# A change to a kernel

A Trainium2 kernel in Tile. Each change is traced through the code before it is run; then its result is given, and at the end why.

## The inputs

From the reference program:

~~~python
D_MODEL = 2048
BATCH = 1
SEQ = 128
DEPTH = 2
DEC_BATCH = 1
DEC_SEQ = 128
PAST_LEN = 128
GRID_W = 64
HEAD_DIM = 128
NA_HEADS = 4
GQA_Q_HEADS = 8
GQA_KV_HEADS = 2
GQA_GROUP = GQA_Q_HEADS // GQA_KV_HEADS
DIFF_HEADS = 4
DIFF_QK_DIM = HEAD_DIM // 2
NA_KH = 8
NA_KW = 16
NA_QC = NA_KW
NA_CB = 2 * NA_KW
Q_BLOCK = 128
D_FF = 4 * D_MODEL
ROPE_THETA = 10000.0
EPS = 1e-6
N_MOD = 6
NEG_BIG = -1e30
NA_W = NA_HEADS * HEAD_DIM
GQA_QW = GQA_Q_HEADS * HEAD_DIM
GQA_KVW = GQA_KV_HEADS * HEAD_DIM
DIFF_W = DIFF_HEADS * HEAD_DIM
D_IN = 3 * NA_W + GQA_QW + 2 * GQA_KVW + 3 * DIFF_W
D_MIX = NA_W + GQA_QW + DIFF_W
IN_SPLITS = (NA_W, 2 * NA_W, 3 * NA_W,
             3 * NA_W + GQA_QW,
             3 * NA_W + GQA_QW + GQA_KVW,
             3 * NA_W + GQA_QW + 2 * GQA_KVW,
             3 * NA_W + GQA_QW + 2 * GQA_KVW + DIFF_W,
             3 * NA_W + GQA_QW + 2 * GQA_KVW + 2 * DIFF_W)
kernel_name = "hybrid_diffusion_prefix_trunk_step"
~~~

The reference program's inputs, by name, type and shape:

~~~text
x_prompt: float32 [1, 128, 2048]
x_sample: float32 [1, 128, 2048]
c: float32 [1, 2048]
cache_na_k: float32 [1, 2, 128, 4, 128]
cache_na_v: float32 [1, 2, 128, 4, 128]
cache_gqa_k: float32 [1, 2, 128, 2, 128]
cache_gqa_v: float32 [1, 2, 128, 2, 128]
cache_diff_k: float32 [1, 2, 128, 4, 128]
cache_diff_v: float32 [1, 2, 128, 4, 128]
c_ctx: float32 [2048]
w_ada: float32 [2, 2048, 12288]
b_ada: float32 [2, 12288]
norm_g: float32 [2, 4, 2048]
w_in: float32 [2, 2048, 4608]
w_out: float32 [2, 2048, 2048]
na_rpb: float32 [2, 4, 15, 31]
gqa_q_g: float32 [2, 128]
gqa_k_g: float32 [2, 128]
diff_lam: float32 [2, 4, 64]
diff_g: float32 [2, 128]
w_up: float32 [2, 2048, 8192]
w_down: float32 [2, 8192, 2048]
~~~

## The kernel

This version passes the check below. Parts that the changes do not touch are left out, as marked.

~~~python
import math
from contextlib import ExitStack
import numpy as np
import concourse.bass as bass
import concourse.tile as tile
from concourse import mybir
from concourse._compat import with_exitstack
F32 = mybir.dt.float32
F32R = mybir.dt.float32r
BF16 = mybir.dt.bfloat16
AF = mybir.ActivationFunctionType
ALU = mybir.AluOpType
AX = mybir.AxisListType
PSUM = bass.MemoryType.PSUM
DRAM = bass.MemoryType.DRAM
L = 2
D = 2048
P = 128
KT = D // P
EPS = 1e-6
NEG = -1e30
NRAW = 5
NW = 3
NTMP = 3
NB = 4
NB0, TAIL = 0, 3
DV0, DV1, NDV = 10, 112, 3
NACC = 4
N3, N2 = 8, 16
C_ID, C_SEL, C_GC, C_GS, C_DC, C_DS, C_MK, C_LO, C_SV, C_END = 0, 128, 160, 288, 416, 480, 544, 608, 609, 865
def _consts():
    c = np.zeros((P, C_END), np.float32)
    c[:, C_ID:C_ID + P] = np.eye(P, dtype=np.float32)
    for g in range(4):
        for v in range(2):
            c[32 * g + v, C_SEL + v] = c[32 * g + v, C_SEL + 2 + v] = 1.0
            for r in (v, 2 + v):
                c[32 * g + r, C_SV + P * v:C_SV + P * (v + 1)] = 1.0
            c[32 * g + 2 + v, C_LO] = -1.0
    t = np.arange(P)
    for half, co, so in ((32, C_GC, C_GS), (16, C_DC, C_DS)):
        inv = (np.float32(10000.0) ** (-np.arange(half, dtype=np.float32) / np.float32(half))).astype(np.float32)
        for ab, pos in enumerate((t // 64, t % 64)):
            ang = (pos.astype(np.float32)[:, None] * inv[None, :]).astype(np.float32)
            cs, sn = np.cos(ang).astype(np.float32), np.sin(ang).astype(np.float32)
            o = 2 * half * ab
            c[:, co + o:co + o + half] = cs
            c[:, co + o + half:co + o + 2 * half] = cs
            c[:, so + o:so + o + half] = -sn
            c[:, so + o + half:so + o + 2 * half] = sn
    qc = (t % 64)[:, None]
    kc = np.arange(64)[None, :]
    ws = np.clip(qc - 8, 0, 48)
    c[:, C_MK:C_MK + 64] = np.where((kc >= ws) & (kc < ws + 16), np.float32(0.0), np.float32(NEG))
    return c
@with_exitstack
def trunk(ctx: ExitStack, tc: tile.TileContext, I, O):
    nc = tc.nc
    pe, act, dve, pool = nc.tensor, nc.scalar, nc.vector, nc.gpsimd
    const = ctx.enter_context(tc.tile_pool(name="const", bufs=1))
    wp = ctx.enter_context(tc.tile_pool(name="wp", bufs=1))
    sp = ctx.enter_context(tc.tile_pool(name="sp", bufs=1))
    ps = ctx.enter_context(tc.tile_pool(name="ps", bufs=1, space=PSUM))
    dp = ctx.enter_context(tc.tile_pool(name="dp", bufs=1, space=DRAM))
    def sb(shape, tag, bufs=1, dt=F32):
        return sp.tile(shape, dt, tag=tag, bufs=bufs, name=tag)
    def psm():
        return ps.tile([P, 512], F32, tag="m", bufs=7 - NACC, name="m")
    cs = const.tile([P, C_SV], F32, name="cs")
    ident = cs[:, C_ID:C_ID + P]
    sv = const.tile([P, 2 * P], F32R, name="sv")
    x = [None, None]
    xd = [I["xp"], I["xs"]]
    sT = const.tile([P, KT, 32], F32, name="sT")
    baT = const.tile([P, L, 96], F32, name="baT")
    ngT = const.tile([P, L, 4, KT], F32, name="ngT")
    hf = const.tile([P, 8], F32, name="hf")
    mods = [[const.tile([P, KT, 2], F32, name=f"mod{l}_{i}") for i in range(4)] for l in range(L)]
    biasB = const.tile([P, 4, P], F32, name="biasB")
    bcs = const.tile([P, 3, P], F32, name="bcs")
    lam = const.tile([P, 1], F32, name="lam")
    ssA = [const.tile([P, 2, 4], F32, name=f"ssA{i}") for i in range(2)]
    st1 = const.tile([P, 8], F32, name="st1")
    def rstd(out, ss, n, width):
        dve.tensor_scalar(out, ss, 1.0 / n, EPS, ALU.mult, ALU.add)
        pool.tensor_tensor(out, out, hf[:, 0:width], ALU.pow)
    def tr(out, in_):
        pe.transpose(out, in_, ident)
    def startup():
# ... lines 90 to 92 left out
        svf = sb([P, 512], "tmp", NTMP)
# ... lines 94 to 102 left out
    def ada_mm(l, sec, blk, kq, raw):
        if kq == 0:
            ada_live["ps"] = ps.tile([P, 512], F32, tag="ada", bufs=1, name="ada")
        pa = ada_live["ps"]
        for g in range(4):
            pe.matmul(pa[32 * g:32 * g + 32, :], sT[:, 4 * kq + g, :], raw[:, g * 512:(g + 1) * 512],
                      start=(kq == 0), stop=(kq == 3), tile_position=(0, 32 * g))
        if kq == 3:
            pt = sb([P, 512], "pt")
            act.activation(pt, pa, AF.Copy)
            fast.append(ada_post(l, sec, blk, pt))
    gcs = {}
    def ada_post(l, sec, blk, pt):
        if sec in (2, 5):
            w = 0 if sec == 2 else 1
            if blk == 0:
                gb = sb([P, 512], "gb")
                gg = sb([P, 512], "gg")
                nc.sync.dma_start(gb, I["gb"][l, w])
                nc.sync.dma_start(gg, I["gg"][l, w])
                gcs[(l, w)] = (sb([P, 512], "gc", dt=F32R), gb, gg)
            gc, gb, gg = gcs[(l, w)]
            yield
            m = psm()
            r = slice(32 * blk, 32 * blk + 32)
            pe.matmul(m[r, :], cs[:, C_SEL:C_SEL + 32], pt, start=True, stop=True, tile_position=(0, 32 * blk))
            yield
            t, h = sb([P, 512], "tmp", NTMP), sb([P, 512], "tmp", NTMP, F32R)
            dve.tensor_tensor(t[r, :], m[r, :], gb[r, :], ALU.add)
            dve.tensor_tensor(t[r, :], t[r, :], gg[r, :], ALU.mult)
            act.activation(h[r, :], t[r, :], AF.Copy)
            dve.scalar_tensor_tensor(gc[r, :], h[r, :].bitcast(F32), cs[r, C_LO:C_LO + 1], t[r, :], ALU.mult, ALU.add)
        else:
            yield
            m = psm()
            for j in range(4):
                tr(m[:, j * P:(j + 1) * P], pt[:, j * P:(j + 1) * P])
            yield
            red = st1[:, 0:8].rearrange("p (j v) -> p j v", v=2)
            dve.tensor_reduce(red, m.rearrange("p (j g c) -> p j c g", g=4, c=32)[:, :, 0:2, :], AX.X, ALU.add)
            mod_fin(l, sec, blk, red)
    def mod_fin(l, sec, blk, red):
        w = 0 if sec < 3 else 1
        is_sc = sec in (1, 4)
        dst = mods[l][2 * w + (0 if is_sc else 1)]
        k0 = 4 * blk
        for v in range(2):
            b = baT[:, l, 16 * sec + k0:16 * sec + k0 + 4]
            o = dst[:, k0:k0 + 4, v]
            if is_sc:
                dve.scalar_tensor_tensor(o, red[:, :, v], 1.0, b, ALU.add, ALU.add)
                dve.tensor_tensor(o, o, ngT[:, l, 2 * w, k0:k0 + 4], ALU.mult)
            else:
                dve.tensor_tensor(o, red[:, :, v], b, ALU.add)
    sB = [None, None]
    dv_live = {}
    def load_sb():
        for v in range(2):
            sB[v] = sb([P, D], "stg", 4)
            nc.sync.dma_start(sB[v], I["crow"][v:v + 1, :].to_broadcast([P, D]))
        for v in range(2):
            act.activation(sB[v], sB[v], AF.Silu)
    def dv_mul(l, sec, blk, j, raw, release):
        if j == 0:
            dv_live["a"] = sb([P, 4, 2, 2], "aacc", 2)
        a = dv_live["a"]
        for v in range(2):
            for h in range(2):
                c = slice(h * 1024, (h + 1) * 1024)
                o = raw[:, c] if v else sb([P, 1024], "tmp", NTMP, BF16)
                dve.scalar_tensor_tensor(o, raw[:, c], 1.0, sB[v][:, c], ALU.mult, ALU.mult,
                                         accum_out=a[:, j, v, h:h + 1])
                if v and h:
                    release()
                yield
        if j == 3:
            red = st1[:, 0:8].rearrange("p (j v) -> p j v", v=2)
            dve.tensor_reduce(red, a, AX.X, ALU.add)
            if sec in (2, 5):
                yield from gate_fin(l, sec, blk, red)
            else:
                mod_fin(l, sec, blk, red)
    def gate_fin(l, sec, blk, red):
        w = 0 if sec == 2 else 1
        gt = sb([P, 4, 32], "ck")
        dve.memset(gt, 0.0)
        k0 = 4 * blk
        for v in range(2):
            dve.tensor_tensor(gt[:, :, v], red[:, :, v], baT[:, l, 16 * sec + k0:16 * sec + k0 + 4], ALU.add)
            dve.tensor_tensor(gt[:, :, v], gt[:, :, v], ngT[:, l, 2 * w + 1, k0:k0 + 4], ALU.mult)
        dve.tensor_copy(gt[:, :, 2:4], gt[:, :, 0:2])
        if blk == 0:
            gcs[(l, w)] = (sb([P, 512], "gc", dt=F32R),)
        gc = gcs[(l, w)][0]
        yield
        m = psm()
        r = slice(32 * blk, 32 * blk + 32)
        for j in range(4):
            pe.matmul(m[r, j * P:(j + 1) * P], gt[:, j, :], ident, start=True, stop=True,
                      tile_position=(0, 32 * blk))
        yield
        h = sb([P, 512], "tmp", NTMP, F32R)
        act.activation(h[r, :], m[r, :], AF.Copy)
        dve.scalar_tensor_tensor(gc[r, :], h[r, :].bitcast(F32), cs[r, C_LO:C_LO + 1], m[r, :], ALU.mult, ALU.add)
    XT = [None] * 4
    xr = [None, None]
    nt = [None]
    def new_xt():
        for f in range(4):
            XT[f] = sb([P, 4, 2, 256], f"XT{f}", dt=F32R)
    def make_xt(l, w, f):
        scl, sh = mods[l][2 * w], mods[l][2 * w + 1]
        c = slice(512 * f, 512 * f + 512)
        for s in range(2):
            r = xr[s][:, s:s + 1]
            xn, t = nt[0][:, 2 * s], nt[0][:, 2 * s + 1]
            if s == 0:
                dve.tensor_scalar(xn, x[s][:, c], r, None, ALU.mult)
            else:
                act.activation(xn, x[s][:, c], AF.Copy, scale=r)
            m = psm()
            for j in range(4):
                k = 4 * f + j
                tr(m[:, j * P:(j + 1) * P], xn[:, j * P:(j + 1) * P])
            step = 2 if f == 0 else 4
            for j in range(4):
                k = 4 * f + j
                jc = slice(j * P, (j + 1) * P)
                if s == 0:
                    dve.tensor_scalar(t[:, jc], m[:, jc], scl[:, k, s:s + 1], sh[:, k, s:s + 1], ALU.mult, ALU.add)
                else:
                    act.activation(t[:, jc], m[:, jc], AF.Identity, bias=sh[:, k, s:s + 1], scale=scl[:, k, s:s + 1])
                if (j + 1) % step == 0:
                    j0 = j + 1 - step
                    tv = t[:, j0 * P:(j + 1) * P].rearrange("p (j q) -> p j q", j=step)
                    hi = XT[f][:, j0:j + 1, 0, s * P:(s + 1) * P]
                    act.activation(hi, tv, AF.Copy)
                    dve.tensor_tensor(XT[f][:, j0:j + 1, 1, s * P:(s + 1) * P], tv, hi.bitcast(F32), ALU.subtract)
    def pre_norm_first():
        nt[0] = sb([P, 4, 512], "big", 5)
        for s in range(2):
            x[s] = sb([P, D], "big", 5)
            nc.sync.dma_start(x[s], xd[s])
        for s in range(2):
            r = st2()
            ss2 = st2()
            for n in range(4):
                j = sb([P, 512], "tmp", NTMP)
                act.activation(j, x[s][:, 512 * n:512 * n + 512], AF.Square, accum_out=ss2[:, n:n + 1])
            dve.tensor_reduce(r[:, s:s + 1], ss2[:, 0:4], AX.X, ALU.add)
            rstd(r[:, s:s + 1], r[:, s:s + 1], D, 1)
            xr[s] = r
    def st2():
        return sb([P, 8], "st2", 8)
    def gate_bc(l, w, s, n):
        m = psm()
        gc = gcs[(l, w)][0]
        r = slice(32 * n, 32 * n + 32)
        pe.matmul(m, sv[r, P * s:P * (s + 1)], gc[r, :], start=True, stop=True,
                  tile_position=(32 * n, 0))
        return m
    def store_x():
        for s in range(2):
            xd[s] = dp.tile([P, D], F32, tag="xd", bufs=4, name="xd")
            nc.sync.dma_start(xd[s], x[s])
    def load_x():
        for s in range(2):
            x[s] = sb([P, D], "stg", 4)
            nc.sync.dma_start(x[s], xd[s])
    def residual(rows, ss, last):
        if not last:
            nt[0] = sb([P, 4, 512], "big", 5)
        for s in range(2):
            r = st2()
            dve.tensor_reduce(r[:, 0:1], ss[:, s, :], AX.X, ALU.add)
            rstd(r[:, 0:1], r[:, 0:1], D, 1)
            ss2 = st2()
            for n in range(4):
                c = slice(n * 512, (n + 1) * 512)
                dve.scalar_tensor_tensor(x[s][:, c], rows[s][:, c], r[:, 0:1], x[s][:, c], ALU.mult, ALU.add)
                if last:
                    nc.sync.dma_start(O["yp" if s == 0 else "ys"][:, c], x[s][:, c])
                else:
                    act.activation(rows[s][:, c], x[s][:, c], AF.Square, accum_out=ss2[:, n:n + 1])
            if not last:
                xr[s] = st2()
                dve.tensor_reduce(xr[s][:, s:s + 1], ss2[:, 0:4], AX.X, ALU.add)
                rstd(xr[s][:, s:s + 1], xr[s][:, s:s + 1], D, 1)
    class Group:
        def __init__(self, ntile, nk, lhs, done, seg=None):
            self.n, self.nk, self.lhs, self.done = ntile, nk, lhs, done
            self.seg = nk if seg is None else seg
            self.acc = None
            self.cnt = 0
        def run(self, steps):
            if self.acc is None:
                self.acc = [[ps.tile([P, 512], F32, tag="acc", bufs=NACC, name="acc") for _ in range(self.n)]
                            for _ in range(2)]
            q, i0 = divmod(self.cnt, self.seg)
            end = i0 + len(steps) == self.seg
            for s in range(2):
                for n in range(self.n):
                    a = self.acc[s][n]
                    for i, (kt, wh, wl) in enumerate(steps):
                        first, last = i0 + i == 0, i0 + i == self.seg - 1
                        c = slice(n * 512, (n + 1) * 512)
                        xh, xl = self.lhs(kt, s, 0), self.lhs(kt, s, 1)
                        pe.matmul(a, xh, wh[:, c], start=first, stop=False)
                        pe.matmul(a, xh, wl[:, c], start=False, stop=False)
                        pe.matmul(a, xl, wh[:, c], start=False, stop=last)
                    if end:
                        self.done(s, n, a, q)
            self.cnt += len(steps)
            if end:
                self.acc = None
        def left(self):
            return self.seg - self.cnt % self.seg
    class UpGroup:
        def __init__(self, done):
            self.done = done
            self.acc = None
            self.cnt = 0
        n = 1
        def run(self, steps):
            if self.acc is None:
                self.acc = [ps.tile([P, 512], F32, tag="acc", bufs=NACC, name="acc") for _ in range(2)]
            end = self.cnt + len(steps) == KT
            for f in range(4):
                a = self.acc[f // 2][:, f % 2 * 256:f % 2 * 256 + 256]
                c = slice(f * P, (f + 1) * P)
                for i, (kt, wh, wl) in enumerate(steps):
                    first = f % 2 == 0 and self.cnt + i == 0
                    last = f % 2 == 1 and self.cnt + i == KT - 1
                    xh, xl = XT[kt // 4][:, kt % 4, 0, :], XT[kt // 4][:, kt % 4, 1, :]
                    pe.matmul(a, wh[:, c], xh, start=first, stop=False)
                    pe.matmul(a, wh[:, c], xl, start=False, stop=False)
                    pe.matmul(a, wl[:, c], xh, start=False, stop=last)
                if end and f % 2:
                    self.done(f // 2, self.acc[f // 2])
            self.cnt += len(steps)
        def left(self):
            return KT - self.cnt
    def lhs_of(tiles, base=0):
        def f(kt, s, p):
            k = kt - base
            return tiles[k // 4][:, k % 4, p, s * P:(s + 1) * P]
# ... lines 349 to 353 left out
        t = sb([P, 512], "tmp", NTMP)
        u = sb([P, 512], "tmp", NTMP)
# ... lines 356 to 368 left out
            j = sb([P, 512], "tmp", NTMP)
# ... lines 370 to 386 left out
        act.activation(dst, mv, AF.Copy, scale=1.0 if scale is None else scale)
    def load_cache(nm, l, w):
        t = sb([P, 512], "ck" if nm.endswith("k") else "cv")
# ... lines 390 to 399 left out
        wk = sb([P, 2, 4, 256], "big", 5)
# ... lines 401 to 453 left out
        ck = load_cache("c_gqa_k", l, 256)
        cv = load_cache("c_gqa_v", l, 256)
# ... lines 456 to 483 left out
        ck = load_cache("c_na_k", l, 512)
        cv = load_cache("c_na_v", l, 512)
# ... lines 486 to 509 left out
    def diff(l, stq, stkv, oT):
        ck = load_cache("c_diff_k", l, 512)
        cv = load_cache("c_diff_v", l, 512)
# ... lines 513 to 526 left out
        for s in range(2):
# ... lines 528 to 531 left out
            wk = sb([P, 2, 4, 256], "big", 5)
# ... lines 533 to 585 left out
            o = sb([P, 512], "tmp", NTMP)
# ... lines 587 to 590 left out
            o = sb([P, 512], "tmp", NTMP)
# ... lines 592 to 596 left out
            for h in range(4):
                tr(m[:, h * P:(h + 1) * P], o[:, h * P:(h + 1) * P])
            yield
            split_out(oT[3], s, m)
    def layer_consts(l):
        li = 0.8 - 0.6 * math.exp(-0.3 * l)
        for i, nm in enumerate(("qg", "kg", "dg")):
            nc.sync.dma_start(bcs[:, i, :], I[nm][l:l + 1, :].to_broadcast([P, P]))
        dve.tensor_scalar(bcs[:, 2, :], bcs[:, 2, :], 1.0 - li, None, ALU.mult)
        tg = ("big", 5) if l == 0 else ("stg", 4)
        lf = sb([P, 512], *tg)
        nc.sync.dma_start(lf[:, 0:256], I["lam"][l:l + 1, :].to_broadcast([P, 256]))
        lv = lf[:, 0:256].rearrange("p (a b d) -> p a b d", a=2, b=2)
        pv = lf[:, 256:384].rearrange("p (a d) -> p a d", a=2)
        dve.tensor_tensor(pv, lv[:, :, 0, :], lv[:, :, 1, :], ALU.mult)
        r = st2()
        dve.tensor_reduce(r[:, 0:2], pv, AX.X, ALU.add)
        act.activation(r[:, 0:2], r[:, 0:2], AF.Exp)
        dve.tensor_tensor(lam, r[:, 0:1], r[:, 1:2], ALU.subtract)
        dve.tensor_scalar(lam, lam, li, None, ALU.add)
        rz = lf[0:12, 384:511]
        dve.memset(rz, 0.0)
        nc.sync.dma_start(rz[:, 48:79], I["rpb"][l])
        sc = dp.tile([12, 64, 127], F32, tag="rpbz", bufs=1, name="rpbz")
        nc.sync.dma_start(sc, rz.unsqueeze(1).to_broadcast([12, 64, 127]))
        for rq in range(2):
            for rk in range(2):
                row = rk - rq + 1
                b0 = sc[row:row + 1, 0, 63:127]
                src = bass.AP(tensor=b0.tensor, offset=b0.offset, ap=[[126, 64], [3 * 64 * 127, 4], [1, 64]])
                nc.sync.dma_start(biasB[rq * 64:(rq + 1) * 64, :, rk * 64:(rk + 1) * 64], src)
        bv = biasB.rearrange("p h (r c) -> p (h r) c", r=2)
        dve.tensor_tensor(bv, bv, cs[:, C_MK:C_MK + 64].unsqueeze(1).to_broadcast([P, 8, 64]), ALU.add)
    items = []
    fast, slow, dvq = [], [], []
    def step_list(lst, n):
        for _ in range(n):
            if not lst:
                return
            try:
                next(lst[0])
            except StopIteration:
                lst.pop(0)
    def drain(g):
        while g in slow or g in fast:
            step_list(fast, 1)
            step_list(slow, 1)
    def call(fn):
        items.append(("call", fn))
    def ada_items(l, secblks):
        return [("ada", I["w_ada"][l, sec * 4 + blk, kq], (l, sec, blk, kq)) for sec, blk in secblks for kq in range(4)]
    def dv_items(l, w):
        blocks = modblocks(0) + modblocks(1) + gateblocks(1)
        return [("dv", I["w_adaT"][blocks.index(b), j], (l, *b, j)) for b in w for j in range(4)]
    def modblocks(w):
        return [(3 * w + i, f) for f in range(4) for i in range(2)]
    def gateblocks(w):
        return [(3 * w + 2, b) for b in range(4)]
    def ahead(ada):
        held = []
        def load():
            for i, it in enumerate(ada):
                t = sb([P, 2048], f"XT{i}")
                nc.sync.dma_start(t, it[1])
                held.append(t)
        def use():
            for t, it in zip(held, ada):
                ada_mm(*it[2], t)
                step_list(fast, 1)
        return load, use
    def weave(trunk_items, fill, tail=0):
        nf = len(fill) - tail
        nt = sum(1 for i in trunk_items if i[0] == "t")
        t = used = 0
        for it in trunk_items:
            items.append(it)
            if it[0] == "t":
                t += 1
                while used < nf and used * nt < t * nf:
                    items.append(fill[used])
                    used += 1
        items.extend(fill[used:])
    def tchunks(src, base, n, grp, kts_of, pre=None):
        out = []
        for c in range(n):
            kts = kts_of(c)
            h = len(kts) // 2
            out.append(("t", src[base + c], grp, (kts[:h], kts[h:]), pre if pre is None else pre(kts)))
        return out
    for l in range(L):
        S = {}
        def stg_done(key, ntile, after=None, S=S, nseg=4 if l == 0 else 1):
            def f(s, n, a, q):
                if key not in S:
                    S[key] = sb([P, 2, ntile, 512], "stg", 4)
                o = S[key][:, s, n, :]
                if q == 0:
                    act.activation(o, a, AF.Copy)
                else:
                    dve.tensor_tensor(o, o, a, ALU.add)
                if s == 1 and n == ntile - 1 and q == nseg - 1 and after is not None:
                    after()
            return f
# ... lines 700 to 713 left out
        wi = I["w_in"][l]
        call(new_xt)
        call(begin)
        after = {"34": None, "56": start_gqa, "78": start_diff, "01": None}
        gr = [Group(2, KT, xl, stg_done(key, 2, after[key]), 4 if l == 0 else None) for key in after]
        cG = [tchunks(wi, 8 * i, 8, g, k2) for i, g in enumerate(gr)]
        g2 = Group(1, KT, xl, stg_done("2", 1, start_na, nseg=1))
        c2 = tchunks(wi, 32, 4, g2, k4)
        mb = modblocks(1)[NDV + 1:] if l else modblocks(1)
        fill = ada_items(l, gateblocks(0) + mb)
        if l == 0:
            items.insert(0, ("call", startup))
            a0 = ada_items(l, [(0, 0), (1, 0)])
            items.extend(a0[:3])
            call(pre_norm_first)
            items.extend(a0[3:])
            for f in range(4):
                call(lambda f=f: (drain_fast(), make_xt(0, 0, f)))
                ch = [c for cg in cG for c in cg[2 * f:2 * f + 2]]
                if f == 1:
                    call(lambda l=l: layer_consts(l))
                if f < 3:
                    weave(ch, ada_items(l, [(0, f + 1), (1, f + 1)]))
                else:
                    weave(ch, fill[:N3])
            weave(c2, fill[N3:N2])
            rest, fill = [], fill[N2:]
        else:
            for f in range(4):
                call(lambda f=f: make_xt(1, 0, f))
            cG[0].insert(3, ("call", store_x))
            rest = [c for cg in cG for c in cg] + c2
        def o_lhs(S=S):
            return lambda kt, s, p: S["oT"][kt // 4][:, kt % 4, p, s * P:(s + 1) * P]
        def need(kts, S=S):
            g = "g_na" if kts[0] < 4 else ("g_gqa" if kts[0] < 12 else "g_diff")
            return lambda: drain(S[g])
        def wout_done(nh, S=S, l=l):
            def f(s, n, a, _):
                drain_fast()
                if "rows" not in S:
                    S["rows"] = [sb([P, D], "stg", 4) for _ in range(2)]
                nt = 2 * nh + n
                c = slice(nt * 512, (nt + 1) * 512)
                j = sb([P, 512], "tmp", NTMP)
                act.activation(j, a, AF.Square, accum_out=ssA[0][:, s, nt:nt + 1])
                m = gate_bc(l, 0, s, nt)
                act.activation(S["rows"][s][:, c], a, AF.Copy)
                dve.tensor_tensor(S["rows"][s][:, c], S["rows"][s][:, c], m, ALU.mult)
                if (nt, s) == (1, 1):
                    load_x()
            return f
        ko = lambda c: [(2 * c + 4) % KT, (2 * c + 5) % KT]
        pre, fill = fill[-4:], fill[:-4]
        load, use = ahead(pre)
        for nh in range(2):
            rest += tchunks(I["w_out"][l], 8 * nh, 8, Group(2, KT, o_lhs(), wout_done(nh)), ko, need)
            if nh == 0:
                rest.append(("call", load))
        weave(rest, fill, TAIL)
        def after_attn(S=S, l=l, use=use):
            use()
            drain_fast()
            new_xt()
            residual(S["rows"], ssA[0], False)
        call(after_attn)
        for f in range(4):
            call(lambda f=f, l=l: make_xt(l, 1, f))
        fill = ada_items(l, gateblocks(1))
        if l + 1 < L:
            items.extend(fill[:NB0])
            fill = fill[NB0:]
        M = {"a": [None] * 16}
        def up_done(g, M=M):
            def f(i, a):
                if i == 0:
                    M["a"][g] = sb([P, 4, 2, 256], "big", 5, F32R)
                A = M["a"][g]
                t = sb([P, 512], "tmp", NTMP)
                act.activation(t, a, AF.Relu)
                act.activation(t, t, AF.Square)
                hi = A[:, 2 * i:2 * i + 2, 0, :]
                tv = t.rearrange("p (f q) -> p f q", f=2)
                act.activation(hi, tv, AF.Copy)
                dve.tensor_tensor(A[:, 2 * i:2 * i + 2, 1, :], tv, hi.bitcast(F32), ALU.subtract)
            return f
        def down_done(q, nh, M=M, l=l):
            def f(s, n, a, _):
                if "rows" not in M:
                    M["rows"] = [sb([P, D], "stg", 4) for _ in range(2)]
                nt = 2 * nh + n
                c = slice(nt * 512, (nt + 1) * 512)
                rw = M["rows"][s]
                if q == 0:
                    act.activation(rw[:, c], a, AF.Copy)
                else:
                    dve.tensor_tensor(rw[:, c], rw[:, c], a, ALU.add)
                if (q, nt, s) == (3, 1, 1):
                    load_x()
                if q == 3:
                    drain_fast()
                    j = sb([P, 512], "tmp", NTMP)
                    act.activation(j, rw[:, c], AF.Square, accum_out=ssA[1][:, s, nt:nt + 1])
                    m = gate_bc(l, 1, s, nt)
                    dve.tensor_tensor(rw[:, c], rw[:, c], m, ALU.mult)
            return f
        if l + 1 < L:
            load, use = ahead(ada_items(1, modblocks(1)[NDV:NDV + 1]))
        rest = []
        for q in range(4):
            for g in range(4):
                rest += tchunks(I["w_up"][l], 4 * (4 * q + g), 4, UpGroup(up_done(4 * q + g)), k4)
                if q == g == 0:
                    rest.insert(3, ("call", store_x))
            for nh in range(2):
                al = lambda kt, s, p, M=M, q=q: M["a"][4 * q + kt // 4][:, kt % 4, p, s * P:(s + 1) * P]
                rest += tchunks(I["w_down"][l], 16 * q + 8 * nh, 8, Group(2, KT, al, down_done(q, nh)), k2)
            if q == 3 and l + 1 < L:
                rest.insert(-8, ("call", load))
        if l + 1 < L:
            dv = dv_items(l + 1, modblocks(0) + modblocks(1)[:NDV])
            n, d = len(fill), len(dv)
            fill = [x for i in range(d) for x in dv[i:i + 1] + fill[i * n // d:(i + 1) * n // d]]
            rest.insert(DV0 - 4, ("call", load_sb))
            weave(rest[:DV0], [])
            weave(rest[DV0:DV1], fill)
            call(lambda: drain_dv())
            call(lambda l=l: layer_consts(l + 1))
            items.extend(rest[DV1:])
        else:
            rest.insert(DV0 - 4, ("call", load_sb))
            weave(rest[:DV0], [])
            weave(rest[DV0:DV1], dv_items(l, gateblocks(1)))
            call(lambda: drain_dv())
            items.extend(rest[DV1:])
        def after_mlp(M=M, l=l, use=use):
            if l + 1 < L:
                use()
            drain_fast()
            residual(M["rows"], ssA[1], l == L - 1)
        call(after_mlp)
    def drain_dv():
        while dvq:
            step_list(dvq, 1)
    def drain_fast():
        while fast:
            step_list(fast, 1)
    chunks = [it for it in items if it[0] != "call"]
    raws = {}
    state = {"dma": 0, "live": 0, "split": 0}
    subs = [(i, j) for i, it in enumerate(chunks) if it[0] == "t" for j in range(2)]
    sub_no = {}
    for k, v in enumerate(subs):
        sub_no[v] = k
    splits = {}
    def issue():
        while state["dma"] < len(chunks) and state["live"] < NRAW:
            i = state["dma"]
            r = wp.tile([P, 2048], F32, tag="raw", bufs=NRAW, name="raw")
            nc.sync.dma_start(r, chunks[i][1])
            raws[i] = r
            state["dma"] += 1
            state["live"] += 1
    def split_to(k):
        while state["split"] <= min(k, len(subs) - 1):
# ... lines 879 to 882 left out
            wh = wp.tile([P, 1024], F32R, tag="wh", bufs=NW, name="wh")
            wl = wp.tile([P, 1024], F32R, tag="wl", bufs=NW, name="wl")
# ... lines 885 to 893 left out
    for it in items:
# ... lines 895 to 898 left out
        if it[0] == "ada":
            l, sec, blk, kq = it[2]
            r = raws.pop(ci)
            ada_mm(l, sec, blk, kq, r)
            state["live"] -= 1
            issue()
            step_list(fast, 1)
        elif it[0] == "dv":
            def release():
                state["live"] -= 1
                issue()
            dvq.append(dv_mul(*it[2], raws.pop(ci), release))
        else:
            if it[4] is not None:
                it[4]()
            g, ksub = it[2], it[3]
            w = 512 * g.n
            whole = g.left() == 2 * len(ksub[0])
            steps = []
            for j in range(2):
                split_to(sub_no[(ci, j)] + NW - 1)
                wh, wl = splits.pop((ci, j))
                steps += [(kt, wh[:, i * w:(i + 1) * w], wl[:, i * w:(i + 1) * w]) for i, kt in enumerate(ksub[j])]
                if not whole:
                    g.run(steps)
                    steps = []
                elif j == 1:
                    g.run(steps)
                step_list(fast, 1)
                step_list(slow, 2)
                step_list(dvq, 1 + (len(dvq) > 1))
        ci += 1
    drain_fast()
def _f(a):
    return np.ascontiguousarray(a)
def _layout(v):
    g = {}
    g["consts"] = _consts()
    g["xp"] = _f(v["x_prompt"].reshape(P, D))
    g["xs"] = _f(v["x_sample"].reshape(P, D))
    g["cT"] = _f(np.stack([v["c_ctx"].reshape(KT, P).T, v["c"].reshape(KT, P).T], 1))
    ba, ng = v["b_ada"], v["norm_g"]
    g["baT"] = _f(ba.reshape(L, 96, P).transpose(2, 0, 1))
    g["ngT"] = _f(ng.reshape(L, 4, KT, P).transpose(3, 0, 1, 2))
    gb = np.zeros((L, 2, 4, 32, 512), np.float32)
    gg = np.zeros((L, 2, 4, 32, 512), np.float32)
    for w in range(2):
        for r in range(4):
            gb[:, w, :, r] = ba.reshape(L, 6, 4, 512)[:, 2 + 3 * w]
            gg[:, w, :, r] = ng.reshape(L, 4, 4, 512)[:, 1 + 2 * w]
    g["gb"], g["gg"] = gb.reshape(L, 2, P, 512), gg.reshape(L, 2, P, 512)
    g["qg"], g["kg"], g["dg"] = _f(v["gqa_q_g"]), _f(v["gqa_k_g"]), _f(v["diff_g"])
    g["lam"] = _f(v["diff_lam"].reshape(L, 256))
    g["rpb"] = _f(v["na_rpb"][:, :, 6:9, :].reshape(L, 12, 31))
    for a, b in (("c_na_k", "cache_na_k"), ("c_na_v", "cache_na_v"), ("c_gqa_k", "cache_gqa_k"),
                 ("c_gqa_v", "cache_gqa_v"), ("c_diff_k", "cache_diff_k"), ("c_diff_v", "cache_diff_v")):
        g[a] = _f(v[b].reshape(L, P, -1))
    def tiles(w, kt):
        l, k, n = w.shape
        return w.reshape(l, k // (P * kt), kt, P, n).transpose(0, 1, 3, 2, 4).reshape(l, k // (P * kt), P, kt * n)
    wa = v["w_ada"].reshape(L, 4, 4, P, 24, 512).transpose(0, 4, 1, 3, 2, 5)
    g["w_ada"] = _f(wa.reshape(L, 24, 4, P, 2048))
    wt = v["w_ada"][1].reshape(D, 2, 3, 4, 4, P).transpose(1, 3, 2, 4, 5, 0)
    g["w_adaT"] = _f(np.concatenate([wt[:, :, :2].reshape(16, 4, P, D), wt[1, :, 2].reshape(4, 4, P, D)]))
    g["crow"] = _f(np.stack([v["c_ctx"].reshape(D), v["c"].reshape(D)]))
    wi = v["w_in"]
    g["w_in"] = _f(np.concatenate(
        [tiles(wi[:, :, o:o + 1024], 2) for o in (1536, 2560, 3584, 0)] + [tiles(wi[:, :, 1024:1536], 4)], 1))
    wo = np.concatenate([v["w_out"][:, 512:], v["w_out"][:, :512]], 1)
    g["w_out"] = _f(np.concatenate([tiles(wo[:, :, o:o + 1024], 2) for o in (0, 1024)], 1))
    g["w_up"] = _f(np.concatenate([tiles(v["w_up"][:, :, o:o + 512], 4) for o in range(0, 8192, 512)], 1))
    g["w_down"] = _f(np.concatenate(
        [tiles(v["w_down"][:, k:k + 2048, o:o + 1024], 2) for k in range(0, 8192, 2048) for o in (0, 1024)], 1))
    return g
_OUTS = {"yp": (P, D), "ys": (P, D), "nk": (L, P, 512), "nv": (L, P, 512), "gk": (L, P, 256), "gv": (L, P, 256),
         "dk": (L, P, 512), "dv": (L, P, 512)}
def build(tc, I, O):
    trunk(tc, I, O)
def kernel(**inputs):
    import concourse.bacc as bacc
    from concourse.bass_utils import run_bass_kernel_spmd
    nc = bacc.Bacc("TRN2", target_bir_lowering=False, num_devices=1)
    arrays = {k + "_in": a for k, a in _layout({k: np.asarray(a) for k, a in inputs.items()}).items()}
    I = {k[:-3]: nc.dram_tensor(k, a.shape, mybir.dt.from_np(a.dtype), kind="ExternalInput").ap()
         for k, a in arrays.items()}
    O = {k: nc.dram_tensor(k + "_out", s, F32, kind="ExternalOutput").ap() for k, s in _OUTS.items()}
    with tile.TileContext(nc) as tc:
        build(tc, I, O)
    r = run_bass_kernel_spmd(nc, [arrays], core_ids=[0]).results[0]
    o = {k: r[k + "_out"] for k in _OUTS}
    kv = [o[k].reshape(1, L, P, -1, 128) for k in ("nk", "nv", "gk", "gv", "dk", "dv")]
    return (o["yp"].reshape(1, P, D), o["ys"].reshape(1, P, D)) + tuple(kv)
~~~

## The check

Each version is built for the chip and then run in the instruction-level simulator with its race detector on. The run must end, and the outputs must be finite and agree with the reference within bounds. A version can fail by a data race, a semaphore race, a deadlock, NaN or inf, wrong values, a read of memory that it has not written, or a refusal by the build. The simulator fills memory that was never written with NaN and refuses most reads of bytes that still belong to an earlier tile. Tile gives a tile its slot at its first write; tiles of one tag take their slots in the order in which the code first writes them, while other ready work may be reordered; a deadlock over slots is found when the kernel is built.

## Change 1, to the kernel above

~~~diff
--- before.py
+++ after.py
@@ -7,7 +7,7 @@
 from concourse._compat import with_exitstack
 F32 = mybir.dt.float32
 F32R = mybir.dt.float32r
-BF16 = mybir.dt.bfloat16
+FP8 = mybir.dt.float8e5
 AF = mybir.ActivationFunctionType
 ALU = mybir.AluOpType
 AX = mybir.AxisListType
@@ -23,17 +23,19 @@
 NW = 3
 NTMP = 3
 NB = 4
-NB0, TAIL = 0, 3
-DV0, DV1, NDV = 10, 112, 3
 NACC = 4
-N3, N2 = 8, 16
-C_ID, C_SEL, C_GC, C_GS, C_DC, C_DS, C_MK, C_LO, C_SV, C_END = 0, 128, 160, 288, 416, 480, 544, 608, 609, 865
+TAIL = 4
+G_A, G_M = [(2, b) for b in range(4)], [(5, b) for b in range(4)]
+M_A = [(i, f) for f in range(4) for i in range(2)]
+M_M = [(3 + i, f) for f in range(4) for i in range(2)]
+DV_BLOCKS = [G_A + M_M[:2] + G_M, M_A + M_M[:4] + G_A[:3] + G_M]
+PE_BLOCKS = [M_A + M_M[2:], M_M[4:] + G_A[3:]]
+C_ID, C_GC, C_GS, C_DC, C_DS, C_MK, C_LO, C_SV, C_END = 0, 128, 256, 384, 448, 512, 576, 577, 833
 def _consts():
     c = np.zeros((P, C_END), np.float32)
     c[:, C_ID:C_ID + P] = np.eye(P, dtype=np.float32)
     for g in range(4):
         for v in range(2):
-            c[32 * g + v, C_SEL + v] = c[32 * g + v, C_SEL + 2 + v] = 1.0
             for r in (v, 2 + v):
                 c[32 * g + r, C_SV + P * v:C_SV + P * (v + 1)] = 1.0
             c[32 * g + 2 + v, C_LO] = -1.0
@@ -113,33 +115,16 @@
             fast.append(ada_post(l, sec, blk, pt))
     gcs = {}
     def ada_post(l, sec, blk, pt):
+        yield
+        m = psm()
+        for j in range(4):
+            tr(m[:, j * P:(j + 1) * P], pt[:, j * P:(j + 1) * P])
+        yield
+        red = st1[:, 0:8].rearrange("p (j v) -> p j v", v=2)
+        dve.tensor_reduce(red, m.rearrange("p (j g c) -> p j c g", g=4, c=32)[:, :, 0:2, :], AX.X, ALU.add)
         if sec in (2, 5):
-            w = 0 if sec == 2 else 1
-            if blk == 0:
-                gb = sb([P, 512], "gb")
-                gg = sb([P, 512], "gg")
-                nc.sync.dma_start(gb, I["gb"][l, w])
-                nc.sync.dma_start(gg, I["gg"][l, w])
-                gcs[(l, w)] = (sb([P, 512], "gc", dt=F32R), gb, gg)
-            gc, gb, gg = gcs[(l, w)]
-            yield
-            m = psm()
-            r = slice(32 * blk, 32 * blk + 32)
-            pe.matmul(m[r, :], cs[:, C_SEL:C_SEL + 32], pt, start=True, stop=True, tile_position=(0, 32 * blk))
-            yield
-            t, h = sb([P, 512], "tmp", NTMP), sb([P, 512], "tmp", NTMP, F32R)
-            dve.tensor_tensor(t[r, :], m[r, :], gb[r, :], ALU.add)
-            dve.tensor_tensor(t[r, :], t[r, :], gg[r, :], ALU.mult)
-            act.activation(h[r, :], t[r, :], AF.Copy)
-            dve.scalar_tensor_tensor(gc[r, :], h[r, :].bitcast(F32), cs[r, C_LO:C_LO + 1], t[r, :], ALU.mult, ALU.add)
+            yield from gate_fin(l, sec, blk, red)
         else:
-            yield
-            m = psm()
-            for j in range(4):
-                tr(m[:, j * P:(j + 1) * P], pt[:, j * P:(j + 1) * P])
-            yield
-            red = st1[:, 0:8].rearrange("p (j v) -> p j v", v=2)
-            dve.tensor_reduce(red, m.rearrange("p (j g c) -> p j c g", g=4, c=32)[:, :, 0:2, :], AX.X, ALU.add)
             mod_fin(l, sec, blk, red)
     def mod_fin(l, sec, blk, red):
         w = 0 if sec < 3 else 1
@@ -154,46 +139,41 @@
                 dve.tensor_tensor(o, o, ngT[:, l, 2 * w, k0:k0 + 4], ALU.mult)
             else:
                 dve.tensor_tensor(o, red[:, :, v], b, ALU.add)
-    sB = [None, None]
+    sB = [const.tile([P, D], F32, name=f"sB{v}") for v in range(2)]
     dv_live = {}
     def load_sb():
         for v in range(2):
-            sB[v] = sb([P, D], "stg", 4)
             nc.sync.dma_start(sB[v], I["crow"][v:v + 1, :].to_broadcast([P, D]))
         for v in range(2):
             act.activation(sB[v], sB[v], AF.Silu)
     def dv_mul(l, sec, blk, j, raw, release):
         if j == 0:
-            dv_live["a"] = sb([P, 4, 2, 2], "aacc", 2)
-        a = dv_live["a"]
+            dv_live[l, sec, blk] = sb([P, 4, 2], "aacc", 3)
+        a = dv_live[l, sec, blk]
         for v in range(2):
-            for h in range(2):
-                c = slice(h * 1024, (h + 1) * 1024)
-                o = raw[:, c] if v else sb([P, 1024], "tmp", NTMP, BF16)
-                dve.scalar_tensor_tensor(o, raw[:, c], 1.0, sB[v][:, c], ALU.mult, ALU.mult,
-                                         accum_out=a[:, j, v, h:h + 1])
-                if v and h:
-                    release()
-                yield
+            o = raw if v else sb([P, D], "junk", 1, FP8)
+            dve.scalar_tensor_tensor(o, raw, 1.0, sB[v], ALU.mult, ALU.mult, accum_out=a[:, j, v:v + 1],
+                                     saturate=None if v else False)
+            if v:
+                release()
+            yield
         if j == 3:
-            red = st1[:, 0:8].rearrange("p (j v) -> p j v", v=2)
-            dve.tensor_reduce(red, a, AX.X, ALU.add)
             if sec in (2, 5):
-                yield from gate_fin(l, sec, blk, red)
+                yield from gate_fin(l, sec, blk, a)
             else:
-                mod_fin(l, sec, blk, red)
+                mod_fin(l, sec, blk, a)
     def gate_fin(l, sec, blk, red):
         w = 0 if sec == 2 else 1
-        gt = sb([P, 4, 32], "ck")
+        gt = sb([P, 4, 32], "gt")
         dve.memset(gt, 0.0)
         k0 = 4 * blk
         for v in range(2):
             dve.tensor_tensor(gt[:, :, v], red[:, :, v], baT[:, l, 16 * sec + k0:16 * sec + k0 + 4], ALU.add)
             dve.tensor_tensor(gt[:, :, v], gt[:, :, v], ngT[:, l, 2 * w + 1, k0:k0 + 4], ALU.mult)
         dve.tensor_copy(gt[:, :, 2:4], gt[:, :, 0:2])
-        if blk == 0:
-            gcs[(l, w)] = (sb([P, 512], "gc", dt=F32R),)
-        gc = gcs[(l, w)][0]
+        if (l, w) not in gcs:
+            gcs[(l, w)] = sb([P, 512], "gc", dt=F32R)
+        gc = gcs[(l, w)]
         yield
         m = psm()
         r = slice(32 * blk, 32 * blk + 32)
@@ -256,7 +236,7 @@
         return sb([P, 8], "st2", 8)
     def gate_bc(l, w, s, n):
         m = psm()
-        gc = gcs[(l, w)][0]
+        gc = gcs[(l, w)]
         r = slice(32 * n, 32 * n + 32)
         pe.matmul(m, sv[r, P * s:P * (s + 1)], gc[r, :], start=True, stop=True,
                   tile_position=(32 * n, 0))
@@ -603,8 +583,7 @@
         for i, nm in enumerate(("qg", "kg", "dg")):
             nc.sync.dma_start(bcs[:, i, :], I[nm][l:l + 1, :].to_broadcast([P, P]))
         dve.tensor_scalar(bcs[:, 2, :], bcs[:, 2, :], 1.0 - li, None, ALU.mult)
-        tg = ("big", 5) if l == 0 else ("stg", 4)
-        lf = sb([P, 512], *tg)
+        lf = sb([P, 512], "cv")
         nc.sync.dma_start(lf[:, 0:256], I["lam"][l:l + 1, :].to_broadcast([P, 256]))
         lv = lf[:, 0:256].rearrange("p (a b d) -> p a b d", a=2, b=2)
         pv = lf[:, 256:384].rearrange("p (a d) -> p a d", a=2)
@@ -643,15 +622,10 @@
             step_list(slow, 1)
     def call(fn):
         items.append(("call", fn))
-    def ada_items(l, secblks):
-        return [("ada", I["w_ada"][l, sec * 4 + blk, kq], (l, sec, blk, kq)) for sec, blk in secblks for kq in range(4)]
-    def dv_items(l, w):
-        blocks = modblocks(0) + modblocks(1) + gateblocks(1)
-        return [("dv", I["w_adaT"][blocks.index(b), j], (l, *b, j)) for b in w for j in range(4)]
-    def modblocks(w):
-        return [(3 * w + i, f) for f in range(4) for i in range(2)]
-    def gateblocks(w):
-        return [(3 * w + 2, b) for b in range(4)]
+    def ada_items(l, blocks):
+        return [("ada", I["w_ada"][_pe_no(l, b), kq], (l, *b, kq)) for b in blocks for kq in range(4)]
+    def dv_items(l, blocks):
+        return [("dv", I["w_adaT"][_dv_no(l, b), j], (l, *b, j)) for b in blocks for j in range(4)]
     def ahead(ada):
         held = []
         def load():
@@ -664,18 +638,22 @@
                 ada_mm(*it[2], t)
                 step_list(fast, 1)
         return load, use
-    def weave(trunk_items, fill, tail=0):
-        nf = len(fill) - tail
+    def weave(trunk_items, fill, dv=(), tail=0):
         nt = sum(1 for i in trunk_items if i[0] == "t")
-        t = used = 0
+        nf = (len(fill) - tail) // 2 * 2
+        t = used = done = 0
         for it in trunk_items:
             items.append(it)
             if it[0] == "t":
                 t += 1
-                while used < nf and used * nt < t * nf:
-                    items.append(fill[used])
-                    used += 1
+                while used < nf and (used + 1) * nt < t * nf:
+                    items.extend(fill[used:used + 2])
+                    used += 2
+                while done < len(dv) and done * nt < t * len(dv):
+                    items.append(dv[done])
+                    done += 1
         items.extend(fill[used:])
+        items.extend(dv[done:])
     def tchunks(src, base, n, grp, kts_of, pre=None):
         out = []
         for c in range(n):
@@ -719,30 +697,35 @@
         cG = [tchunks(wi, 8 * i, 8, g, k2) for i, g in enumerate(gr)]
         g2 = Group(1, KT, xl, stg_done("2", 1, start_na, nseg=1))
         c2 = tchunks(wi, 32, 4, g2, k4)
-        mb = modblocks(1)[NDV + 1:] if l else modblocks(1)
-        fill = ada_items(l, gateblocks(0) + mb)
         if l == 0:
             items.insert(0, ("call", startup))
-            a0 = ada_items(l, [(0, 0), (1, 0)])
+            fill = ada_items(0, M_M[2:])
+            dv = dv_items(0, G_A + M_M[:2])
+            a0 = ada_items(0, M_A[:2])
             items.extend(a0[:3])
             call(pre_norm_first)
             items.extend(a0[3:])
             for f in range(4):
                 call(lambda f=f: (drain_fast(), make_xt(0, 0, f)))
                 ch = [c for cg in cG for c in cg[2 * f:2 * f + 2]]
+                if f == 0:
+                    ch.insert(4, ("call", load_sb))
                 if f == 1:
                     call(lambda l=l: layer_consts(l))
                 if f < 3:
-                    weave(ch, ada_items(l, [(0, f + 1), (1, f + 1)]))
+                    weave(ch, ada_items(0, M_A[2 * f + 2:2 * f + 4]), dv[:3] if f else ())
+                    dv = dv[3:] if f else dv
                 else:
-                    weave(ch, fill[:N3])
-            weave(c2, fill[N3:N2])
-            rest, fill = [], fill[N2:]
+                    weave(ch, fill[:4], dv[:6])
+            weave(c2, fill[4:6], dv[6:10])
+            rest, fill, dv = [], fill[6:], dv[10:]
         else:
             for f in range(4):
                 call(lambda f=f: make_xt(1, 0, f))
             cG[0].insert(3, ("call", store_x))
             rest = [c for cg in cG for c in cg] + c2
+            fill = ada_items(1, G_A[3:] + M_M[5:])
+            dv = dv_items(1, G_A[:3])
         def o_lhs(S=S):
             return lambda kt, s, p: S["oT"][kt // 4][:, kt % 4, p, s * P:(s + 1) * P]
         def need(kts, S=S):
@@ -770,19 +753,16 @@
             rest += tchunks(I["w_out"][l], 8 * nh, 8, Group(2, KT, o_lhs(), wout_done(nh)), ko, need)
             if nh == 0:
                 rest.append(("call", load))
-        weave(rest, fill, TAIL)
+        weave(rest, fill, dv, TAIL)
         def after_attn(S=S, l=l, use=use):
             use()
+            drain_dv()
             drain_fast()
             new_xt()
             residual(S["rows"], ssA[0], False)
         call(after_attn)
         for f in range(4):
             call(lambda f=f, l=l: make_xt(l, 1, f))
-        fill = ada_items(l, gateblocks(1))
-        if l + 1 < L:
-            items.extend(fill[:NB0])
-            fill = fill[NB0:]
         M = {"a": [None] * 16}
         def up_done(g, M=M):
             def f(i, a):
@@ -808,8 +788,6 @@
                     act.activation(rw[:, c], a, AF.Copy)
                 else:
                     dve.tensor_tensor(rw[:, c], rw[:, c], a, ALU.add)
-                if (q, nt, s) == (3, 1, 1):
-                    load_x()
                 if q == 3:
                     drain_fast()
                     j = sb([P, 512], "tmp", NTMP)
@@ -818,34 +796,29 @@
                     dve.tensor_tensor(rw[:, c], rw[:, c], m, ALU.mult)
             return f
         if l + 1 < L:
-            load, use = ahead(ada_items(1, modblocks(1)[NDV:NDV + 1]))
+            load, use = ahead(ada_items(1, M_M[4:5]))
         rest = []
         for q in range(4):
             for g in range(4):
                 rest += tchunks(I["w_up"][l], 4 * (4 * q + g), 4, UpGroup(up_done(4 * q + g)), k4)
-                if q == g == 0:
-                    rest.insert(3, ("call", store_x))
             for nh in range(2):
                 al = lambda kt, s, p, M=M, q=q: M["a"][4 * q + kt // 4][:, kt % 4, p, s * P:(s + 1) * P]
                 rest += tchunks(I["w_down"][l], 16 * q + 8 * nh, 8, Group(2, KT, al, down_done(q, nh)), k2)
             if q == 3 and l + 1 < L:
                 rest.insert(-8, ("call", load))
         if l + 1 < L:
-            dv = dv_items(l + 1, modblocks(0) + modblocks(1)[:NDV])
-            n, d = len(fill), len(dv)
-            fill = [x for i in range(d) for x in dv[i:i + 1] + fill[i * n // d:(i + 1) * n // d]]
-            rest.insert(DV0 - 4, ("call", load_sb))
-            weave(rest[:DV0], [])
-            weave(rest[DV0:DV1], fill)
+            g, m = dv_items(0, G_M), dv_items(1, M_A + M_M[:4])
+            dv = [x for i in range(16) for x in m[3 * i:3 * i + 3] + g[i:i + 1]]
+            weave(rest[:2], [])
+            weave(rest[2:118], [], dv)
             call(lambda: drain_dv())
             call(lambda l=l: layer_consts(l + 1))
-            items.extend(rest[DV1:])
+            items.extend(rest[118:])
         else:
-            rest.insert(DV0 - 4, ("call", load_sb))
-            weave(rest[:DV0], [])
-            weave(rest[DV0:DV1], dv_items(l, gateblocks(1)))
+            weave(rest[:2], [])
+            weave(rest[2:100], [], dv_items(1, G_M))
             call(lambda: drain_dv())
-            items.extend(rest[DV1:])
+            items.extend(rest[100:])
         def after_mlp(M=M, l=l, use=use):
             if l + 1 < L:
                 use()
@@ -860,7 +833,7 @@
             step_list(fast, 1)
     chunks = [it for it in items if it[0] != "call"]
     raws = {}
-    state = {"dma": 0, "live": 0, "split": 0}
+    state = {"dma": 0, "live": 0, "split": 0, "credit": 0.0}
     subs = [(i, j) for i, it in enumerate(chunks) if it[0] == "t" for j in range(2)]
     sub_no = {}
     for k, v in enumerate(subs):
@@ -908,6 +881,8 @@
                 state["live"] -= 1
                 issue()
             dvq.append(dv_mul(*it[2], raws.pop(ci), release))
+            while len(dvq) > 2:
+                step_list(dvq, 1)
         else:
             if it[4] is not None:
                 it[4]()
@@ -926,9 +901,16 @@
                     g.run(steps)
                 step_list(fast, 1)
                 step_list(slow, 2)
-                step_list(dvq, 1 + (len(dvq) > 1))
+                state["credit"] += 0.5 + 0.5 * (len(dvq) > 1)
+                if state["credit"] >= 1.0:
+                    step_list(dvq, 1)
+                    state["credit"] -= 1.0
         ci += 1
     drain_fast()
+def _pe_no(l, b):
+    return PE_BLOCKS[l].index(b) + l * len(PE_BLOCKS[0])
+def _dv_no(l, b):
+    return DV_BLOCKS[l].index(b) + l * len(DV_BLOCKS[0])
 def _f(a):
     return np.ascontiguousarray(a)
 def _layout(v):
@@ -940,13 +922,6 @@
     ba, ng = v["b_ada"], v["norm_g"]
     g["baT"] = _f(ba.reshape(L, 96, P).transpose(2, 0, 1))
     g["ngT"] = _f(ng.reshape(L, 4, KT, P).transpose(3, 0, 1, 2))
-    gb = np.zeros((L, 2, 4, 32, 512), np.float32)
-    gg = np.zeros((L, 2, 4, 32, 512), np.float32)
-    for w in range(2):
-        for r in range(4):
-            gb[:, w, :, r] = ba.reshape(L, 6, 4, 512)[:, 2 + 3 * w]
-            gg[:, w, :, r] = ng.reshape(L, 4, 4, 512)[:, 1 + 2 * w]
-    g["gb"], g["gg"] = gb.reshape(L, 2, P, 512), gg.reshape(L, 2, P, 512)
     g["qg"], g["kg"], g["dg"] = _f(v["gqa_q_g"]), _f(v["gqa_k_g"]), _f(v["diff_g"])
     g["lam"] = _f(v["diff_lam"].reshape(L, 256))
     g["rpb"] = _f(v["na_rpb"][:, :, 6:9, :].reshape(L, 12, 31))
@@ -956,10 +931,10 @@
     def tiles(w, kt):
         l, k, n = w.shape
         return w.reshape(l, k // (P * kt), kt, P, n).transpose(0, 1, 3, 2, 4).reshape(l, k // (P * kt), P, kt * n)
-    wa = v["w_ada"].reshape(L, 4, 4, P, 24, 512).transpose(0, 4, 1, 3, 2, 5)
-    g["w_ada"] = _f(wa.reshape(L, 24, 4, P, 2048))
-    wt = v["w_ada"][1].reshape(D, 2, 3, 4, 4, P).transpose(1, 3, 2, 4, 5, 0)
-    g["w_adaT"] = _f(np.concatenate([wt[:, :, :2].reshape(16, 4, P, D), wt[1, :, 2].reshape(4, 4, P, D)]))
+    wa = v["w_ada"].reshape(L, 4, 4, P, 6, 4, 512).transpose(0, 4, 5, 1, 3, 2, 6)
+    g["w_ada"] = _f(np.stack([wa[l][b].reshape(4, P, 2048) for l in range(L) for b in PE_BLOCKS[l]]))
+    wt = v["w_ada"].reshape(L, D, 6, 4, 4, P).transpose(0, 2, 3, 4, 5, 1)
+    g["w_adaT"] = _f(np.stack([wt[l][b] for l in range(L) for b in DV_BLOCKS[l]]))
     g["crow"] = _f(np.stack([v["c_ctx"].reshape(D), v["c"].reshape(D)]))
     wi = v["w_in"]
     g["w_in"] = _f(np.concatenate(
@@ -977,7 +952,7 @@
 def kernel(**inputs):
     import concourse.bacc as bacc
     from concourse.bass_utils import run_bass_kernel_spmd
-    nc = bacc.Bacc("TRN2", target_bir_lowering=False, num_devices=1)
+    nc = bacc.Bacc("TRN2", target_bir_lowering=False, num_devices=1, dynamic_dma_scratch_size=1024)
     arrays = {k + "_in": a for k, a in _layout({k: np.asarray(a) for k, a in inputs.items()}).items()}
     I = {k[:-3]: nc.dram_tensor(k, a.shape, mybir.dt.from_np(a.dtype), kind="ExternalInput").ap()
          for k, a in arrays.items()}
~~~

### Trace

**Step 1. The hunks in order.**
- BF16 becomes `FP8`; `DV0`, `N3` and the like go; block lists `G_A`, `M_A`, `M_M`, `DV_BLOCKS`, `PE_BLOCKS` arrive; the `C_SEL` columns go.
- `ada_post`: gate blocks now use the transposes, `red` in `st1`, then `gate_fin`; tags `gb` and `gg` go.
- `sB` moves from tag `stg` to two const tiles; `dv_mul` does 2048 columns per instruction, with an FP8 `junk` tile; `aacc` is [P,4,2], 3 slots.
- `gate_fin`: tag `gt`; `gc` (one slot) is taken at the first block of (l,w). `gate_bc` loses `[0]`.
- `layer_consts`: `lf` moves to tag `cv`.
- `ada_items`, `dv_items` and `weave` are rewritten; `weave` spreads a second list `dv`.
- Layer schedules: layer 0 gets DVE gate blocks during attention; layer 1 gets `dv_items(1, G_A[:3])`. `drain_dv()` is added to `after_attn`.
- MLP: `store_x` and `load_x` are removed.
- Main loop: `dvq` is capped at 2, and stepping goes by `credit`.
- Host layouts follow the block lists; `dynamic_dma_scratch_size=1024`.

Parts of startup, attention, `split_to` and the main loop's dispatch are left out.

**Step 2. Does the space grow?** Per partition: `sB` +16384, `junk` +2048, `gt` +512, `aacc` 128 to 96 (-32), `gb` and `gg` -4096, `cs` -128. The net is +14688 bytes. The scratch argument falls to 1024; the Trainium skill gives 16 KiB as the usual carveout, so 15360 bytes come back if that was the default. The growth fits in that, and the total cannot be formed from the printed lines.

**Step 3. Are the new operands of `dv_mul` legal, and is the sum still right?** `accum_out=a[:, j, v:v+1]` is fp32 and SBUF; the FP8 output is a discard tile in SBUF that nobody reads. `j` 0..3 and `v` 0..1 fill all eight columns of `a` before `gate_fin` or `mod_fin` reads `red[:, :, v]`, a [P,4] view. Whether the builder takes `saturate=False` is not shown by the printed lines; nothing printed speaks against it.

**Step 4. Can two blocks mix in `st1` or `aacc`?** `red` in `st1` is read in the same `next` call that writes it, because `gate_fin` yields only after copying into `gt`. `step_list` steps only `lst[0]`, so dv items run one after another; items of two blocks alternate in layer 0's MLP, but `dv_live[l, sec, blk]` gives each block its own `aacc` tile. Closed by the same `next` call for `st1` and by the key of `dv_live` for `aacc`.

**Step 5. Does x survive the MLP without `store_x`?** `load_x` in `wout_done` puts x in two `stg` slots; `M["rows"]` takes the other two once `S["rows"]` is done. `sB` no longer wants any. Layer 1 stores x through `cG[0].insert(3, ("call", store_x))`, before the next `load_x`. The slot count is 2 + 2 = 4. This closes.

**Step 6. `lf` in tag `cv`.** All its uses are inside `layer_consts`, called at f == 1 before `start_gqa`, and again in the MLP after the attention caches. There is no cycle.

**Step 7. Is each `gc` row group written before `gate_bc` reads it, in layer 0?** `wout_done` calls `drain_fast()`, which does not touch `dvq`. The DVE gate items are the first 16 of `dv`: 3 + 3 + 6 + 4 are emitted by the end of `c2`. At most two are left queued, costing at most 3 + 5 calls. Seven `w_out` chunks (14 sub-steps), plus forced steps from the cap, come before the first `wout_done`. With two queued, credit is 1.0 per sub-step. Even block 3, needed only at chunk 16, is ready. Closed for layer 0.

**Step 8. The same question in layer 1.** `rest` holds 4 x 8 + 4 + 16 = 52 "t" items; the two calls are not counted. `dv` has 3 x 4 = 12 items. The loop `while done < len(dv) and done * nt < t * len(dv)` emits item i at the first t with 52 i < 12 t:
- i = 3 (block 0, j = 3): 156 < 168, t = 14.
- i = 7 (block 1, j = 3): 364 < 372, t = 31.
- i = 8, 9, 10: t = 35, 40, 44.
- i = 11 (block 2, j = 3): 572 < 576, t = 48; at t = 47 it is 564, too small.

`Group(2, KT, ...)` for nh = 0 finishes at t = 44 and needs blocks 0 and 1, both long done. The group for nh = 1 finishes at t = 52 and calls `gate_bc(l, 0, s, 2)`, which reads `gc[64:96]`.

**Step 9. How many calls does item 11 need?** First `next`: v = 0 multiply. Second: v = 1 multiply. Third: past the loop into `gate_fin`, up to its first `yield`. Fourth: `psm()` and the four matmuls, to the second `yield`. Fifth: `act.activation(h[r, :], ...)` and `dve.scalar_tensor_tensor(gc[r, :], ...)`. The write of `gc` rows 64..95 is thus in call five.

**Step 10. How many calls does it get?** Item 10 enters after t = 44 and needs three calls; at one call per chunk it ends by t = 47, so item 11 stands alone from t = 48. With one entry, `credit` gains 0.5 per sub-step: one call per chunk. Chunks 49, 50 and 51 give three calls. In chunk 52, `whole` is true (`left()` is 2 and `2 * len(ksub[0])` is 2), so j = 0 runs no matmuls and may give one more call, according to the leftover half credit. At j = 1, `g.run(steps)` comes before the stepping. That is three or four calls, never five.

**Step 11. Does anything else drain `dvq` first?** The cap `while len(dvq) > 2` does not apply to one entry. `need` drains `slow` and `fast` only. `drain_fast()` in `wout_done` loops on `fast`. The new `drain_dv()` is in `after_attn`, after all of chunk 52. No printed line closes the gap; the left-out dispatch lines are not relied on.

**Step 12. What does the read meet?** `gcs[(1,0)]` exists, with blocks 0 and 1 written, and block 3 through the PE path (the first four `fill` items). Rows 64..95 are not yet written under this tile. The tag `gc` has one slot, held before by the (0,1) gate tile, so those bytes are the old tile's. In program order the matmul of `gate_bc` precedes the write, so dependency tracking orders the write after the read and cannot repair it.

**Step 13. Remaining places.** In both MLPs `drain_dv()` comes before the first `down_done` call with q == 3, so (0,1) and (1,1) are complete. `after_attn` drains before the mods are read by `make_xt`. Host orders `_pe_no` and `_dv_no` match the stacked lists.

**Step 14. Weighing.** One fault stands and holds on every schedule: in layer 1, `gate_bc` for n = 2 reads `gc` rows 64..95 one or two generator steps before they are written. The forecast is a refused read of bytes that still hold the earlier gate tile; NaN or wrong values would only follow if that read were let through.

Verdict before the run: it reads memory that it has not written, or goes out of bounds (chance of passing: 6 in 100).

### Result

The version read memory that it had not written, or went out of bounds.

~~~text
RuntimeError: Attempt to read data for sbuf tensor gc_11159 (id: 1534) accessed memory that's potentially conflicting with
  - gc_5344 (line 68, id: 770)
~~~

## Trying a fix

Steps 8 to 12 found it: gc_11159 is likely the (1,0) gate tile, read by `gate_bc` in rows 64..95 while they still belong to gc_5344, likely the (0,1) tile. A repair can empty `dvq` before `gate_bc`; `wout_done` is the reader, and item 11 is queued by then.

~~~diff
--- before.py
+++ after.py
@@ -735,4 +735,5 @@
             def f(s, n, a, _):
                 drain_fast()
+                drain_dv()
                 if "rows" not in S:
                     S["rows"] = [sb([P, D], "stg", 4) for _ in range(2)]
~~~

Item 11 enters after t = 48, so `drain_dv()` at chunk 52 runs its remaining calls and writes rows 64..95 before `gate_bc` reads them. No generator is running inside `g.run`, and no tile is added to the space. The risk is a slot cycle, since `release()` may now issue a `raw` load and `gate_fin` may take one `m` slot with four accumulators live; both are freed by earlier work. A later hidden fault remains possible. Chance of passing: 88 in 100.

The patched version passed the check.

The run confirms that with `drain_dv()` in `wout_done` the rows are written before `gate_bc` reads them; the patched version was not run on a chip. The patch cures the fault and keeps the DVE gate blocks. Emptying all of `dvq` is more than a repair must do, since only the gate items for the rows about to be read have to be finished: in layer 0 the same call also pulls forward `M_M[:2]` work, which no `gate_bc` reads. `down_done` needs no mending, since in both MLPs `drain_dv()` already comes before the first `down_done` call with q == 3; in layer 0 it stands after six of that group's eight chunks, which is still before the call.

## Why change 1 failed

The rule comes from the code and the message: `gate_bc` must be traced after the instruction that writes the `gc` rows it reads, because Tile orders a read only after writes that precede it in program order.

The kernel before the change made these layer 1 attention gates through `ada_post` in `fast`, which `drain_fast()` empties in `wout_done`. A chip would be harmed too: the matmul precedes the write in program order, so it would use stale gate rows (not run).

The trace in hindsight. The forecast was right, down to the kind of failure. Steps 8 to 11 decided it, and their counts hold when recounted, as do the 14688 bytes of step 2 and the layer 0 count of step 7. That step 12 names the (0,1) gate tile as the old holder fits the message but stays likely, since the message gives no layer. The failing version was built and simulated, so the doubts of steps 2 and 3 over space and `saturate=False` are settled for the build. Step 11 noted the left-out dispatch lines and did not rest on them; the pass of the patched version bears out the missing drain that it found.

To carry over. When work moves from a queue that its consumer drains to one that it does not, count generator calls from the last item's entry to the final write, and compare them with the steps granted before the first read.
